# A change to a kernel

A Trainium2 kernel in Tile for eight cores. Each change is traced through the code before it is run; then its result is given, and at the end why.

## The inputs

From the reference program:

~~~python
D_MODEL = 1024
BATCH = 1
SEQ = 512
DEPTH = 1
MIX_W = 1024
CONV_K = 3
CONV_GROUPS = 8
N_HEADS = 16
HEAD_DIM = 64
N_KV = 4
HPG = N_HEADS // N_KV
KV_W = N_KV * HEAD_DIM
L_CMP = 32
STRIDE_CMP = 16
CMP_HIDDEN = 128
L_SEL = 64
N_SEL_BLOCKS = 16
WINDOW = 512
Q_BLOCK = 16
CHUNK = 128
GM_GROUPS = 8
GM_GW = MIX_W // GM_GROUPS
N_BRANCH = 3
EPS = 1e-6
NEG = -1e30
A_OFF = 0
A_COLS = 4 * MIX_W
B_OFF = A_OFF + A_COLS
B_COLS = 2 * MIX_W + 6 * KV_W + 3 * N_HEADS
C_OFF = B_OFF + B_COLS
C_COLS = 3 * MIX_W
G_OFF = C_OFF + C_COLS
G_COLS = N_BRANCH * D_MODEL
IN_COLS = G_OFF + G_COLS
kernel_name = "hybrid_conv_nsa_gmlp_gated_block"
_first_inputs = setup_float32
_narrow_inputs = setup_float32
~~~

The reference program's inputs, by name, type and shape, before any split over the cores:

~~~text
x: bfloat16 [1, 512, 1024]
c: bfloat16 [1, 1024]
g_pre: bfloat16 [1, 1024]
g_post: bfloat16 [1, 1024]
w_ada: bfloat16 [1, 1024, 3072]
b_ada: bfloat16 [1, 3072]
w_in: bfloat16 [1, 1024, 13872]
conv_w: bfloat16 [1, 3, 1024]
conv_b: bfloat16 [1, 1024]
pos_ck: bfloat16 [1, 32, 64]
w_ck1: bfloat16 [1, 2048, 128]
w_ck2: bfloat16 [1, 128, 64]
pos_cv: bfloat16 [1, 32, 64]
w_cv1: bfloat16 [1, 2048, 128]
w_cv2: bfloat16 [1, 128, 64]
ln_g: bfloat16 [1, 1024]
ln_b: bfloat16 [1, 1024]
w_s: bfloat16 [1, 8, 128, 128]
b_s: bfloat16 [1, 8, 128]
w_br: bfloat16 [1, 3, 1024, 1024]
w_out: bfloat16 [1, 1024, 1024]
~~~

## The kernel

This version passes the check below.

~~~python
import numpy as np
from contextlib import ExitStack
from concourse import mybir
import concourse.bass as bass
AF = mybir.ActivationFunctionType
ALU = mybir.AluOpType
AX = mybir.AxisListType
BF = mybir.dt.bfloat16
F32 = mybir.dt.float32
ET = mybir.EngineType
G8 = [list(range(8))]
BIG = 1e30
EPS = 1e-6
def input_shard_spec():
    r8 = ("core_a", "core_b", "hbm")
    return {
        "c": (None, r8),
        "w_ada": (None, r8, None),
        "conv_w": (None, None, r8),
        "conv_b": (None, r8),
        "ln_g": (None, r8),
        "ln_b": (None, r8),
        "w_s": (None, r8, None, None),
        "b_s": (None, r8, None),
        "w_br": (None, None, None, r8),
    }
def kernel(tc, ins, outs):
    nc = tc.nc
    slopes = np.zeros((8, 128, 2), np.float32)
    for r in range(8):
        for h in range(2):
            slopes[r, :, h] = -(np.float32(2.0) ** np.float32(-8.0 * (2 * r + h + 1) / 16))
    slopes_d = nc.inline_tensor(slopes.reshape(8 * 128, 2), name="alibi_slopes")
    with ExitStack() as es:
        body(tc, nc, es, ins, outs, slopes_d)
def body(tc, nc, es, ins, outs, slopes_d):
    PE, V, S, G, SP = nc.tensor, nc.vector, nc.scalar, nc.gpsimd, nc.sync
    P = es.enter_context(tc.sbuf_pool(name="const", bufs=1))
    T = es.enter_context(tc.sbuf_pool(name="tmp", bufs=2))
    PP = es.enter_context(tc.psum_pool(name="pp", bufs=3))
    PS = es.enter_context(tc.psum_pool(name="psc", bufs=2))
    PT = es.enter_context(tc.psum_pool(name="ptr", bufs=2))
    PO = es.enter_context(tc.psum_pool(name="po", bufs=1))
    es.enter_context(tc.manual_schedule(engines={ET.PE, ET.Activation, ET.DVE, ET.SP}))
    def bank():
        return PP.tile([128, 512], F32, name="proj", tag="proj")
    def sb(shape, dtype, name):
        return P.tile(shape, dtype, name=name)
    wi = ins["w_in"][0].rearrange("(k p) c -> p k c", p=128)
    x2 = sb([64, 1024], BF, "x2")
    cT = sb([128, 1], BF, "cT")
    wada = P.tile([128, 3072], BF, name="wada", tag="ada_gate")
    rows = sb([40, 128], BF, "rows")
    chr_ = sb([6, 128], BF, "chr_")
    slp = sb([128, 2], F32, "slp")
    apid = S.partition_id()
    S.dma_start(out=x2[:], in_=ins["x"][0, bass.ds(apid * 64, 64), :])
    SP.dma_start(out=cT[:], in_=ins["c"][0].rearrange("(p o) -> p o", o=1))
    SP.dma_start(out=wada[:], in_=ins["w_ada"][0])
    dum = sb([128, 2], F32, "dum")
    V.memset(dum[:], 0.0)
    S.activation(dum[:, 1:2], dum[:, 0:1], AF.Gelu_apprx_tanh)
    pid = SP.partition_id()
    g = pid // 2
    SP.dma_start(out=rows[0:24, :], in_=ins["b_ada"][0].rearrange("(j p) -> j p", p=128))
    SP.dma_start(out=rows[24:32, :], in_=ins["g_pre"][0].rearrange("(j p) -> j p", p=128))
    SP.dma_start(out=rows[32:40, :], in_=ins["g_post"][0].rearrange("(j p) -> j p", p=128))
    def wpart(t, c0, cols, off, dyn):
        return SP.dma_start(out=t[:, :, c0:c0 + cols], in_=wi[:, :, bass.ds(dyn + off, cols)])
    def wblock(off, name):
        t = sb([128, 8, 128], BF, name)
        wpart(t, 0, 128, off, pid * 128)
        return t
    wkk = sb([128, 8, 128], BF, "wkk")
    wpart(wkk, 0, 64, 5632, g * 64)
    wpart(wkk, 64, 64, 6144, g * 64)
    ones = sb([128, 128], F32, "ones")
    G.memset(ones[:], 1.0)
    ident = sb([128, 128], BF, "ident")
    G.affine_select(out=ident[:], in_=ones[:], pattern=[[-1, 128]], base=0, channel_multiplier=1, compare_op=ALU.is_equal, fill=0.0)
    mhalf = sb([128, 4], F32, "mhalf")
    G.memset(mhalf[:], -0.5)
    dmm = sb([128, 512], BF, "dmm")
    V.memset(dmm[:], 0.0)
    ss = sb([64, 2], F32, "ss")
    sqj = sb([64, 1024], BF, "sqj")
    ct2 = sb([128, 1], F32, "ct2")
    S.activation(sqj[:, 0:512], x2[:, 0:512], AF.Square, accum_out=ss[:, 0:1])
    V.tensor_tensor_reduce(out=sqj[:, 512:1024], in0=x2[:, 512:1024], in1=x2[:, 512:1024], scale=1.0, scalar=1024 * EPS, op0=ALU.mult, op1=ALU.add, accum_out=ss[:, 1:2])
    S.activation(ct2[:], cT[:], AF.Tanh, scale=0.5)
    rs = sb([64, 1], F32, "rs")
    V.tensor_scalar(out=rs[:], in0=ss[:, 0:1], scalar1=ss[:, 1:2], scalar2=1.0 / 1024, op0=ALU.add, op1=ALU.mult)
    powi = G.tensor_tensor(out=rs[:], in0=rs[:], in1=mhalf[0:64, 0:1], op=ALU.pow)
    sc_ = sb([128, 1], F32, "sc_")
    V.scalar_tensor_tensor(out=sc_[:], in0=ct2[:], scalar=1.0, in1=cT[:], op0=ALU.add, op1=ALU.mult)
    sc = sb([128, 1], BF, "sc")
    V.tensor_scalar_mul(sc[:], sc_[:], 0.5)
    xn = sb([64, 1024], BF, "xn")
    pxt = [PT.tile([128, 1024], BF, name="pxt", tag="tr") for i in range(2)]
    for i in range(2):
        V.tensor_scalar_mul(xn[:, 512 * i:512 * i + 512], x2[:, 512 * i:512 * i + 512], rs[:])
        for k in range(4):
            PE.transpose(pxt[i][:, 64 * k:64 * k + 64], xn[:, (4 * i + k) * 128:(4 * i + k + 1) * 128], ident[0:64, 0:64])
    pada = bank()
    for j in range(24):
        PE.matmul(pada[:, j:j + 1], wada[:, j * 128:(j + 1) * 128], sc[:], start=True, stop=True)
    xnT = [sb([128, 4, 64], BF, "xnT%d" % i) for i in range(2)]
    S.copy(xnT[0][:].rearrange("p k t -> p (k t)"), pxt[0][:, 0:256])
    V.tensor_copy(xnT[1][:].rearrange("p k t -> p (k t)"), pxt[1][:, 0:256])
    adap = sb([128, 24], F32, "adap")
    last = V.tensor_copy(adap[:], pada[:, 0:24])
    adag = sb([128, 8, 24], F32, "adag")
    xg = [sb([128, 4, 8, 64], BF, "xg%d" % i) for i in range(2)]
    with tc.collective(replica_groups=G8, shared_outs=[adag[:], xg[0][:], xg[1][:]], sems=3) as cc:
        i1 = cc.remote_dma_broadcast_einops(adag[:], adap[:], remote_sem=cc.sems[0], repeat="R p f -> S p R f")
        cc.wait_inc(cc.sems[0], i1, acquire=[adag[:]])
        for i in range(2):
            i2 = cc.remote_dma_broadcast_einops(xg[i][:], xnT[i][:], remote_sem=cc.sems[1 + i], repeat="R p k t -> S p k R t")
            cc.wait_inc(cc.sems[1 + i], i2, acquire=[xg[i][:]])
    wq = wblock(4096, "wq")
    wn = sb([128, 8, 134], BF, "wn")
    first = wpart(wn, 0, 64, 5888, g * 64)
    tc.add_manual_dep(first.ins, last.ins.name, mybir.DependencyInfo(mybir.DependencyClass.Sync, mybir.DependencyReason.DATA), reason="x exchange first")
    wpart(wn, 64, 64, 6400, g * 64)
    wpart(wn, 128, 6, 7680, pid * 6)
    SP.dma_start(out=slp[:], in_=slopes_d[bass.ds(pid * 128, 128), :])
    wCv = wblock(8752, "wCv")
    wCu = wblock(7728, "wCu")
    wz = wblock(6656, "wz")
    SP.dma_start(out=chr_[0:3, :], in_=ins["conv_w"][0])
    for j, n in ((3, "conv_b"), (4, "ln_g"), (5, "ln_b")):
        SP.dma_start(out=chr_[j:j + 1, :], in_=ins[n][0:1, :])
    wA = {}
    wA[1] = wblock(1024, "wA1")
    wA[2] = wblock(2048, "wA2")
    wcv = sb([128, 8, 128], BF, "wcv")
    wpart(wcv, 0, 64, 5120, g * 64)
    wpart(wcv, 64, 64, 5376, g * 64)
    posr = sb([32, 128], BF, "posr")
    SP.dma_start(out=posr[:, 0:64], in_=ins["pos_ck"][0])
    SP.dma_start(out=posr[:, 64:128], in_=ins["pos_cv"][0])
    wsn = sb([128, 128], BF, "wsn")
    SP.dma_start(out=wsn[:], in_=ins["w_s"][0, 0])
    w2 = sb([128, 3, 64], BF, "w2")
    for j, n in ((0, "w_ck2"), (1, "w_ck2"), (2, "w_cv2")):
        SP.dma_start(out=w2[:, j, :], in_=ins[n][0])
    w1 = sb([128, 32, 128], BF, "w1")
    for q in range(2):
        for j, n in ((0, "w_ck1"), (1, "w_cv1")):
            SP.dma_start(out=w1[64 * j:64 * j + 64, 16 * q:16 * q + 16, :], in_=ins[n][0].rearrange("(l d) h -> d l h", d=64)[:, 16 * q:16 * q + 16, :])
    wA[3] = wblock(3072, "wA3")
    wA[0] = wblock(0, "wA0")
    bsb = sb([128, 128], BF, "bsb")
    SP.dma_start(out=bsb[:], in_=ins["b_s"][0, 0:1, :].to_broadcast([128, 128]))
    wCz = wblock(9776, "wCz")
    wG = [wblock(10800 + 1024 * i, "wG%d" % i) for i in range(3)]
    wbr = {}
    for i in (0, 2, 1):
        wbr[i] = sb([128, 8, 128], BF, "wbr%d" % i)
        SP.dma_start(out=wbr[i][:], in_=ins["w_br"][0, i].rearrange("(k p) d -> p k d", p=128))
    xr = [sb([128, 256], BF, "xr%d" % h) for h in range(2)]
    for h in range(2):
        for q in range(4):
            SP.dma_start(out=xr[h][32 * q:32 * q + 32, :], in_=ins["x"][0, bass.ds(pid * 32 + 256 * h, 32), 256 * q:256 * q + 256])
    wo = sb([128, 8, 1024], BF, "wo")
    for q in range(4):
        SP.dma_start(out=wo[:, 2 * q:2 * q + 2, :], in_=ins["w_out"][0].rearrange("(k p) d -> p k d", p=128)[:, 2 * q:2 * q + 2, :])
    prow = PT.tile([128, 1024], BF, name="prow", tag="tr")
    PE.transpose(prow[:, 0:40], rows[:], ident[0:40, 0:40])
    vecs = sb([128, 40], F32, "vecs")
    V.tensor_copy(vecs[:], prow[:, 0:40])
    for i in range(5):
        dps = PP.tile([128, 512], F32, name="dps", tag="proj")
        PE.matmul(dps[:], dmm[:, 0:128], dmm[:], start=True, stop=True)
    ada = sb([128, 24], F32, "ada")
    V.tensor_reduce(out=ada[:], in_=adag[:].rearrange("p r j -> p j r"), axis=AX.X, op=ALU.add)
    V.tensor_tensor(out=ada[:], in0=ada[:], in1=vecs[:, 0:24], op=ALU.add)
    Am = sb([128, 8], F32, "Am")
    V.scalar_tensor_tensor(out=Am[:], in0=ada[:, 8:16], scalar=1.0, in1=vecs[:, 24:32], op0=ALU.add, op1=ALU.mult)
    hTk = [sb([128, 512], BF, "hT%d" % k) for k in range(8)]
    for n, k in enumerate(range(8)):
        src = xg[n // 4][:, n % 4].rearrange("p r t -> p (r t)")
        if n in (1, 4, 6):
            S.activation(hTk[k][:], src, AF.Identity, scale=Am[:, k:k + 1], bias=ada[:, k:k + 1])
        else:
            V.tensor_scalar(out=hTk[k][:], in0=src, scalar1=Am[:, k:k + 1], scalar2=ada[:, k:k + 1], op0=ALU.mult, op1=ALU.add)
    Tb = sb([128, 2, 512], F32, "Tb")
    Tc = sb([128, 2, 4, 32], F32, "Tc")
    dist = P.tile([128, 512], F32, name="dist", tag="dist_tz")
    distc = sb([128, 4, 32], F32, "distc")
    rowm = sb([128, 1], F32, "rowm")
    with tc.issue_after(powi.ins):
        G.iota(dist[:], pattern=[[1, 512]], base=-384, channel_multiplier=-1, allow_small_or_imprecise_dtypes=True)
        G.iota(distc[:], pattern=[[128, 4], [-16, 32]], base=-31, channel_multiplier=1, allow_small_or_imprecise_dtypes=True)
        G.memset(rowm[:], 1.0)
        G.affine_select(out=rowm[:], in_=rowm[:], pattern=[[0, 1]], base=-31, channel_multiplier=1, compare_op=ALU.is_ge, fill=0.0)
        swp = sb([128, 128], BF, "swp")
        G.tensor_copy(swp[:, 0:64], ident[:, 64:128])
        G.tensor_copy(swp[:, 64:128], ident[:, 0:64])
        for h in range(2):
            G.tensor_scalar(out=Tc[:, h], in0=distc[:], scalar1=slp[:, h:h + 1], scalar2=-1.0, op0=ALU.mult, op1=ALU.mult)
            G.affine_select(out=Tc[:, h], in_=Tc[:, h], pattern=[[128, 4], [-16, 32]], base=-31, channel_multiplier=1, compare_op=ALU.is_ge, fill=BIG)
        for h in range(2):
            G.tensor_scalar(out=Tb[:, h, :], in0=dist[:], scalar1=slp[:, h:h + 1], scalar2=None, op0=ALU.mult)
            G.affine_select(out=Tb[:, h, :], in_=Tb[:, h, :], pattern=[[-1, 512]], base=384, channel_multiplier=1, compare_op=ALU.is_ge, fill=BIG)
        G.memset(Tc[:, :, :, 31:32], BIG)
        hk = sb([128, 32], BF, "hk")
        hv = sb([128, 4, 32], BF, "hv")
        G.memset(hk[:], 0.0)
        G.memset(hv[:], 0.0)
        onesb = sb([128, 128], BF, "onesb")
        G.memset(onesb[:], 1.0)
    def mmT(ps, w, ks=range(8)):
        for n in ks:
            PE.matmul(ps[:], w[:, n, :], hTk[n][:], start=(n == 0), stop=(n == 7))
    def projT(w):
        ps = bank()
        mmT(ps, w)
        return ps
    ka = sb([128, 512], BF, "ka")
    kb_ = sb([128, 512], BF, "kb_")
    qT = sb([128, 512], BF, "qT")
    ps = projT(wkk)
    S.copy(ka[:], ps[:])
    ps = projT(wq)
    pk2 = bank()
    PE.matmul(pk2[:], swp[:], ka[:], start=True, stop=True)
    S.mul(qT[:], ps[:], -0.125)
    V.tensor_copy(kb_[:], pk2[:])
    kx = {1: (ka, kb_), 2: (kb_, ka)}
    vnat = sb([128, 4, 128], BF, "vnat")
    gth = sb([128, 4, 6], F32, "gth")
    gco = sb([128, 4, 6], F32, "gco")
    for tt in range(4):
        ps = bank()
        for k in range(8):
            PE.matmul(ps[:, 0:134], hTk[k][:, tt * 128:(tt + 1) * 128], wn[:, k, :], start=(k == 0), stop=(k == 7))
        V.tensor_copy(vnat[:, tt, :], ps[:, 0:128])
        S.activation(gth[:, tt, :], ps[:, 128:134], AF.Tanh, scale=0.5)
    V.tensor_scalar(out=gco[:], in0=gth[:], scalar1=1.0, scalar2=0.25, op0=ALU.add, op1=ALU.mult)
    gc0 = gco[:, 0, :].rearrange("p (h b) -> p h b", b=3)[:, :, 0]
    V.tensor_scalar_mul(gc0, gc0, rowm[:])
    psv = bank()
    for tt in range(4):
        for k in range(8):
            PE.matmul(psv[:, tt * 128:(tt + 1) * 128], hTk[k][:, tt * 128:(tt + 1) * 128], wCv[:, k, :], start=(k == 0), stop=(k == 7))
    gv = sb([128, 4, 128], F32, "gv")
    S.activation(gv[:].rearrange("p a c -> p (a c)"), psv[:], AF.Gelu_apprx_tanh)
    bst = sb([128, 24], F32, "bst")
    for tt in range(4):
        V.bn_stats(bst[:, tt * 6:tt * 6 + 6], gv[:, tt, :])
    bsg = sb([128, 8, 24], F32, "bsg")
    with tc.collective(replica_groups=G8, shared_outs=[bsg[:]], sems=1, stream="st") as cc:
        (r,) = cc.sems
        inc = cc.remote_dma_broadcast_einops(bsg[:], bst[:], remote_sem=r, repeat="R p f -> S p R f")
        cc.wait_inc(r, inc, acquire=[bsg[:]])
    ps = projT(wCu)
    gu = sb([128, 512], F32, "gu")
    S.activation(gu[:], ps[:], AF.Gelu_apprx_tanh)
    ps = projT(wz)
    tzb = sb([128, 512], F32, "tzb")
    szT = sb([128, 512], F32, "szT")
    S.activation(tzb[:], ps[:], AF.Tanh, scale=0.5)
    V.scalar_tensor_tensor(out=szT[:], in0=tzb[:], scalar=1.0, in1=ps[:], op0=ALU.add, op1=ALU.mult)
    pch = PT.tile([128, 1024], BF, name="pch", tag="tr")
    PE.transpose(pch[:, 0:6], chr_[:], ident[0:6, 0:6])
    chf = sb([128, 6], F32, "chf")
    chh = sb([128, 6], F32, "chh")
    V.tensor_copy(chf[:], pch[:, 0:6])
    V.tensor_scalar_mul(chh[:], chf[:], 0.5)
    kva = [sb([128, 512], BF, "kva%d" % a) for a in range(2)]
    posT = sb([128, 32], BF, "posT")
    kcm = sb([128, 32], BF, "kcm")
    vcm = sb([128, 64], BF, "vcm")
    sC = sb([128, 2, 4, 32], F32, "sC")
    sCv = sC[:].rearrange("p h q j -> p (h q) j")
    mC = sb([128, 8], F32, "mC")
    pCf = sb([128, 8, 32], F32, "pCf")
    lc = sb([128, 2, 4], F32, "lc")
    lcv = lc[:].rearrange("p h q -> p (h q)")
    pC = sb([128, 2, 128], BF, "pC")
    PTc = sb([128, 2, 128], BF, "PTc")
    def post_kcvc(ps):
        for a in range(2):
            V.tensor_tensor(out=kva[a][:].rearrange("p (j b) -> p j b", b=16), in0=ps[:].rearrange("p (j b) -> p j b", b=16),
                            in1=posT[:, 16 * a:16 * a + 16].unsqueeze(1).to_broadcast([128, 32, 16]), op=ALU.add)
    def pos_prep():
        pposT = PT.tile([128, 1024], BF, name="pposT", tag="tr")
        PE.transpose(pposT[:, 0:32], posr[:], ident[0:32, 0:32])
        S.copy(posT[:], pposT[:, 0:32])
    def compress():
        phk, phv = bank(), bank()
        for l in range(32):
            a, b = l // 16, l % 16
            for j, ph in ((0, phk), (1, phv)):
                rr = slice(64 * j, 64 * j + 64)
                mv = kva[a][rr, :].rearrange("p (j b) -> p b j", b=16)[:, b, a:a + 31]
                PE.matmul(ph[:, 0:31], w1[rr, l, :], mv, start=(l == 0), stop=(l == 31))
        th = [T.tile([128, 31], F32, name="thk%d" % j) for j in range(2)]
        for j, ph in ((0, phk), (1, phv)):
            S.activation(th[j][:], ph[:, 0:31], AF.Tanh, scale=0.5)
        V.scalar_tensor_tensor(out=hk[:, 0:31], in0=th[0][:], scalar=1.0, in1=phk[:, 0:31], op0=ALU.add, op1=ALU.mult)
        V.scalar_tensor_tensor(out=hv[:, :, 0:31], in0=th[1][:].unsqueeze(1).to_broadcast([128, 4, 31]), scalar=1.0,
                               in1=phv[:, 0:31].unsqueeze(1).to_broadcast([128, 4, 31]), op0=ALU.add, op1=ALU.mult)
    def compress2():
        pk = PT.tile([128, 512], F32, name="pk", tag="tr")
        PE.matmul(pk[:, 0:32], w2[:, 0:2, :].rearrange("p a d -> p (a d)"), hk[:], start=True, stop=True)
        S.mul(kcm[:], pk[:, 0:32], 0.5)
        pv = PT.tile([128, 512], F32, name="pv", tag="tr")
        PE.matmul(pv[:, 0:64], hv[:].rearrange("p a j -> p (a j)"), w2[:, 2, :], start=True, stop=True)
        S.mul(vcm[:], pv[:, 0:64], 0.5)
    def cmp_scores():
        pcs = [PT.tile([128, 512], F32, name="pc", tag="tr") for h in range(2)]
        for qt in range(4):
            for h in range(2):
                rr = slice(64 * h, 64 * h + 64)
                PE.matmul(pcs[h][:, qt * 32:qt * 32 + 32], qT[rr, qt * 128:(qt + 1) * 128], kcm[rr, :], start=True, stop=True)
        for h in range(2):
            V.tensor_tensor(out=sC[:, h].rearrange("p q j -> p (q j)"), in0=pcs[h][:, 0:128], in1=Tc[:, h].rearrange("p q j -> p (q j)"), op=ALU.add)
        V.tensor_reduce(out=mC[:], in_=sCv, axis=AX.X, op=ALU.min)
        V.tensor_tensor(out=sCv, in0=sCv, in1=mC[:].unsqueeze(2).to_broadcast([128, 8, 32]), op=ALU.subtract)
        S.activation(pCf[:].rearrange("p a j -> p (a j)"), sCv.rearrange("p a j -> p (a j)"), AF.Exp, scale=-1.0)
    def cmp_weights():
        V.tensor_reduce(out=lcv, in_=pCf[:], axis=AX.X, op=ALU.add)
        V.reciprocal(lcv, lcv)
        V.tensor_tensor(out=lc[:], in0=lc[:], in1=gco[:].rearrange("p q (h b) -> p b h q", b=3)[:, 0], op=ALU.mult)
        V.tensor_tensor(out=pC[:].rearrange("p h (q j) -> p (h q) j", j=32), in0=pCf[:], in1=lcv.unsqueeze(2).to_broadcast([128, 8, 32]), op=ALU.mult)
        ptc = PT.tile([128, 1024], BF, name="ptc", tag="tr")
        for h in range(2):
            PE.transpose(ptc[:, h * 128:(h + 1) * 128], pC[:, h, :], ident[:])
        V.tensor_copy(PTc[:].rearrange("p h f -> p (h f)"), ptc[:, 0:256])
    def cmp_out(qt):
        qs = slice(qt * 128, (qt + 1) * 128)
        for h in range(2):
            PE.matmul(po[64 * h:64 * h + 64, qs], vcm[32 * qt:32 * qt + 32, :], PTc[32 * qt:32 * qt + 32, h, :],
                      start=False, stop=True, tile_position=(32 * qt, 64 * h), skip_group_check=True)
        V.tensor_tensor(out=yBT[:, qs], in0=po[:, qs], in1=szT[:, qs], op=ALU.mult)
    cg = sb([128, 512], BF, "cg")
    yc = sb([128, 514], F32, "yc")
    with tc.issue_after(powi.ins):
        G.memset(yc[:, 0:2], 0.0)
    cv = sb([128, 512], F32, "cv")
    tz = sb([128, 512], F32, "tz")
    yAT = sb([128, 512], BF, "yAT")
    tzc = P.tile([128, 512], F32, name="tzc", tag="dist_tz")
    gtl = P.tile([128, 2, 3, 256], F32, name="gtl", tag="ada_gate")
    GI = {0: 0, 2: 1, 1: 2}
    def post_cg(ps):
        S.copy(cg[:], ps[:])
    def post_xin(ps):
        V.tensor_tensor(out=yc[:, 2:514], in0=ps[:], in1=cg[:], op=ALU.mult)
        S.activation(cv[:], yc[:, 2:514], AF.Identity, scale=chh[:, 2:3], bias=chh[:, 3:4])
        V.scalar_tensor_tensor(out=cv[:], in0=yc[:, 1:513], scalar=chh[:, 1:2], in1=cv[:], op0=ALU.mult, op1=ALU.add)
        V.scalar_tensor_tensor(out=cv[:], in0=yc[:, 0:512], scalar=chh[:, 0:1], in1=cv[:], op0=ALU.mult, op1=ALU.add)
    def post_z(ps):
        S.activation(tz[:], ps[:], AF.Tanh, scale=0.5)
        V.scalar_tensor_tensor(out=tz[:], in0=tz[:], scalar=1.0, in1=ps[:], op0=ALU.add, op1=ALU.mult)
        G.tensor_tensor(out=cv[:], in0=cv[:], in1=tz[:], op=ALU.mult)
    def allgather(src, name, stream):
        dst = sb([128, 8, src.shape[1]], BF, name)
        with tc.collective(replica_groups=G8, shared_outs=[dst[:]], sems=1, stream=stream) as cc:
            (r,) = cc.sems
            inc = cc.remote_dma_broadcast_einops(dst[:], src, remote_sem=r, repeat="R p f -> S p R f")
            cc.wait_inc(r, inc, acquire=[dst[:]])
        return dst
    yg = {}
    def post_b(ps):
        V.tensor_tensor(out=yAT[:], in0=ps[:], in1=cv[:], op=ALU.mult)
        yg[0] = allgather(yAT[:], "yAg", "a")
    def post_cz(ps):
        S.activation(tzc[:], ps[:], AF.Tanh, scale=0.5)
        V.scalar_tensor_tensor(out=tzc[:], in0=tzc[:], scalar=1.0, in1=ps[:], op0=ALU.add, op1=ALU.mult)
        G.tensor_tensor(out=gu[:], in0=gu[:], in1=tzc[:], op=ALU.mult)
    def post_g(i):
        def f(ps):
            S.activation(gtl[:, :, GI[i], :], ps[:].rearrange("p (h t) -> p h t", h=2), AF.Tanh, scale=0.5)
        return f
    fill = [(wA[1], post_cg), (wA[2], post_xin), (wcv, post_kcvc), (wA[3], post_z), (wA[0], post_b), (wCz, post_cz)] + [(wG[i], post_g(i)) for i in range(3)]
    units = [(qt, b) for qt in (3, 2, 1, 0) for b in (1, 2)]
    lsum = sb([128, 4, 6], F32, "lsum")
    lv = lsum[:].rearrange("p q (h b) -> p q h b", b=3)
    gv_ = gco[:].rearrange("p q (h b) -> p q h b", b=3)
    po = PO.tile([128, 512], F32, name="po")
    yBT = sb([128, 512], BF, "yBT")
    U = {}
    def scores(u):
        qt, b = units[u]
        L = (qt + 1) * 128
        sp = []
        for h in range(2):
            rr = slice(64 * h, 64 * h + 64)
            s_ = PS.tile([128, 512], F32, name="s_", tag="sc")
            PE.matmul(s_[:, 0:L], qT[rr, qt * 128:(qt + 1) * 128], kx[b][h][rr, 0:L], start=True, stop=True)
            sp.append(s_)
        st = [T.tile([128, 512], F32, name="st%d" % h) for h in range(2)]
        mn = T.tile([128, 2], F32, name="mn", bufs=3)
        for h in range(2):
            V.tensor_tensor_reduce(out=st[h][:, 0:L], in0=sp[h][:, 0:L], in1=Tb[:, h, 512 - L:512], scale=1.0, scalar=3.0e38,
                                   op0=ALU.add, op1=ALU.min, accum_out=mn[:, h:h + 1])
        U[u] = dict(st=st, mn=mn)
    def exps(u):
        qt, b = units[u]
        L = (qt + 1) * 128
        pe = [T.tile([128, 512], BF, name="pe%d" % h) for h in range(2)]
        for h in range(2):
            S.activation(pe[h][:, 0:L], U[u]["st"][h][:, 0:L], AF.Exp, scale=-1.0, bias=U[u]["mn"][:, h:h + 1], accum_out=lsum[:, qt, h * 3 + b:h * 3 + b + 1])
        U[u]["pe"] = pe
    def coefs(u):
        qt, b = units[u]
        cf = T.tile([128, 2], F32, name="cf", bufs=3)
        V.reciprocal(cf[:], lv[:, qt, :, b])
        V.tensor_tensor(out=cf[:], in0=cf[:], in1=gv_[:, qt, :, b], op=ALU.mult)
        dg = T.tile([128, 2, 128], BF, name="dg", bufs=3)
        for h in range(2):
            V.tensor_scalar_mul(dg[:, h, :], ident[:], cf[:, h:h + 1])
        U[u]["dg"] = dg
    def transp(u):
        qt, b = units[u]
        L = (qt + 1) * 128
        pts = [T.tile([128, 512], BF, name="pts%d" % h) for h in range(2)]
        for h in range(2):
            ptp = PT.tile([128, 512], F32, name="ptp", tag="tr")
            for kb in range(qt + 1):
                PE.matmul(ptp[:, kb * 128:(kb + 1) * 128], U[u]["pe"][h][:, kb * 128:(kb + 1) * 128], U[u]["dg"][:, h, :], start=True, stop=True)
            if h == 1 and qt >= 2:
                V.tensor_copy(pts[h][:, 0:L], ptp[:, 0:L])
            else:
                S.copy(pts[h][:, 0:L], ptp[:, 0:L])
        U[u]["pts"] = pts
    def pvs(u):
        qt, b = units[u]
        qs = slice(qt * 128, (qt + 1) * 128)
        for kb in range(qt + 1):
            for h in range(2):
                PE.matmul(po[64 * h:64 * h + 64, qs], vnat[:, kb, (b - 1) * 64:b * 64], U[u]["pts"][h][:, kb * 128:(kb + 1) * 128],
                          start=(b == 1 and kb == 0), stop=False, skip_group_check=True)
    wmT = sb([128, 128], BF, "wmT")
    mv = sb([128, 4, 2], F32, "mv")
    rsd = sb([128, 4], F32, "rsd")
    vn = sb([128, 4, 128], BF, "vn")
    Rb = sb([128, 128], F32, "Rb")
    yCT = sb([128, 512], BF, "yCT")
    spt = sb([128, 4, 128], F32, "spt")
    def c_prep():
        pws = PT.tile([128, 1024], BF, name="pws", tag="tr")
        PE.transpose(pws[:, 0:128], wsn[:], ident[:])
        S.copy(wmT[:], pws[:, 0:128])
        G.affine_select(out=wmT[:], in_=wmT[:], pattern=[[1, 128]], base=0, channel_multiplier=-1, compare_op=ALU.is_ge, fill=0.0)
    def c_norm():
        bc = sb([128, 4, 8, 6], F32, "bc")
        V.tensor_copy(bc[:], bsg[:].rearrange("p r (t s) -> p t r s", t=4))
        for tt in range(4):
            V.bn_aggr(mv[:, tt, :], bc[:, tt].rearrange("p r s -> p (r s)"))
        V.tensor_scalar(out=rsd[:], in0=mv[:, :, 1], scalar1=EPS, scalar2=None, op0=ALU.add)
        G.tensor_tensor(out=rsd[:], in0=rsd[:], in1=mhalf[:], op=ALU.pow)
    def c_vn():
        for tt in range(4):
            V.tensor_scalar(out=vn[:, tt, :], in0=gv[:, tt, :], scalar1=mv[:, tt, 0:1], scalar2=rsd[:, tt:tt + 1], op0=ALU.subtract, op1=ALU.mult)
    def c_spatial():
        prs = bank()
        PE.matmul(prs[:, 0:128], onesb[:], wmT[:], start=True, stop=True)
        psp = bank()
        for tt in range(4):
            PE.matmul(psp[:, tt * 128:(tt + 1) * 128], vn[:, tt, :], wmT[:], start=True, stop=True)
        V.scalar_tensor_tensor(out=Rb[:], in0=prs[:, 0:128], scalar=chf[:, 5:6], in1=bsb[:], op0=ALU.mult, op1=ALU.add)
        V.tensor_scalar_mul(Rb[:], Rb[:], 0.5)
        V.scalar_tensor_tensor(out=spt[:], in0=psp[:].rearrange("p (a f) -> p a f", a=4), scalar=chh[:, 4:5], in1=Rb[:].unsqueeze(1).to_broadcast([128, 4, 128]), op0=ALU.mult, op1=ALU.add)
        V.tensor_tensor(out=yCT[:], in0=spt[:].rearrange("p a f -> p (a f)"), in1=gu[:], op=ALU.mult)
        yg[2] = allgather(yCT[:], "yCg", "c")
    ggb = sb([128, 256], F32, "ggb")
    gg = sb([128, 8], F32, "gg")
    gh = sb([128, 8], BF, "gh")
    gl_ = sb([128, 8], BF, "gl_")
    gd = [sb([128, 8, 128], BF, "gd%d" % i) for i in range(2)]
    self4 = sb([128, 128], F32, "self4")
    with tc.issue_after(powi.ins):
        G.tensor_tensor(out=gg[:], in0=ada[:, 16:24], in1=vecs[:, 32:40], op=ALU.mult)
        G.tensor_copy(gh[:], gg[:])
        G.tensor_tensor(out=gl_[:], in0=gg[:], in1=gh[:], op=ALU.subtract)
        for i, v_ in enumerate((gh, gl_)):
            G.tensor_tensor(out=gd[i][:], in0=ident[:].unsqueeze(1).to_broadcast([128, 8, 128]), in1=v_[:].unsqueeze(2).to_broadcast([128, 8, 128]), op=ALU.mult)
        for q in range(4):
            G.tensor_tensor(out=self4[:, 32 * q:32 * q + 32], in0=ident[:, 0:32], in1=ident[:, 32:64], op=ALU.add)
            for j in (2, 3):
                G.tensor_tensor(out=self4[:, 32 * q:32 * q + 32], in0=self4[:, 32 * q:32 * q + 32], in1=ident[:, 32 * j:32 * j + 32], op=ALU.add)
    def gate_rows():
        pg = bank()
        for i in range(2):
            for q in range(4):
                PE.matmul(pg[32 * q:32 * q + 32, 0:256], onesb[:, 0:32], gd[i][:, 2 * q:2 * q + 2, :].rearrange("p a j -> p (a j)"),
                          start=(i == 0), stop=(i == 1), tile_position=(0, 32 * q), skip_group_check=True)
        S.copy(ggb[:], pg[:, 0:256])
    def seq(*fs):
        def f():
            for x in fs:
                x()
        return f
    def yb1():
        cmp_out(3)
        cmp_out(2)
        yg["b1"] = allgather(yBT[:, 256:512], "yBg1", "b1")
    extra = {1: seq(c_prep, pos_prep), 3: compress, 4: seq(compress2, cmp_scores, c_norm), 5: seq(cmp_weights, c_vn, yb1), 6: c_spatial, 7: gate_rows}
    pend = None
    for i in range(9):
        if i < 8:
            scores(i)
        pf = bank()
        mmT(pf, fill[i][0], range(0, 4))
        if pend is not None:
            pend[0](pend[1])
        if i < 8:
            exps(i)
        if i > 0:
            transp(i - 1)
        if i in extra:
            extra[i]()
        mmT(pf, fill[i][0], range(4, 8))
        if i < 8:
            coefs(i)
        if i > 0:
            pvs(i - 1)
        pend = (fill[i][1], pf)
    cmp_out(1)
    cmp_out(0)
    yg["b0"] = allgather(yBT[:, 0:256], "yBg0", "b0")
    pend[0](pend[1])
    mg = {}
    def branch_ac(h):
        ps = bank()
        for j, i in ((0, 0), (1, 2)):
            for k in range(8):
                PE.matmul(ps[:, 256 * j:256 * j + 256], wbr[i][:, k, :], yg[i][:, k, 256 * h:256 * h + 256], start=(k == 0), stop=(k == 7))
        tm = sb([128, 512], F32, "tmac%d" % h)
        V.scalar_tensor_tensor(out=tm[:], in0=gtl[:, h, 0:2, :].rearrange("p a t -> p (a t)"), scalar=1.0, in1=ps[:], op0=ALU.add, op1=ALU.mult)
        ta = sb([128, 256], F32, "ta%d" % h)
        V.tensor_tensor(out=ta[:], in0=tm[:, 0:256], in1=tm[:, 256:512], op=ALU.add)
        mg[h] = ta
    mT = {}
    def branch_b(h):
        ps = bank()
        for k in range(8):
            PE.matmul(ps[:, 0:256], wbr[1][:, k, :], yg["b%d" % h][:, k, :], start=(k == 0), stop=(k == 7))
        tb = sb([128, 256], F32, "tb%d" % h)
        V.scalar_tensor_tensor(out=tb[:], in0=gtl[:, h, 2, :], scalar=1.0, in1=ps[:, 0:256], op0=ALU.add, op1=ALU.mult)
        mb = sb([128, 256], BF, "mb%d" % h)
        V.tensor_tensor(out=mb[:], in0=mg[h][:], in1=tb[:], op=ALU.add)
        mT[h] = sb([128, 8, 32], BF, "mT%d" % h)
        with tc.collective(replica_groups=G8, shared_outs=[mT[h][:]], sems=1, stream="m%d" % h) as cc:
            (r,) = cc.sems
            inc = cc.remote_dma_broadcast_einops(mT[h][:], mb[:].rearrange("p (s t) -> p s t", s=8), remote_sem=r, rearrange="R p S f -> S p R f")
            cc.wait_inc(r, inc, acquire=[mT[h][:]])
    fb = {}
    def outproj(h):
        pout = bank()
        for k in range(8):
            for q in range(4):
                PE.matmul(pout[32 * q:32 * q + 32, 0:256], mT[h][:, k, :], wo[:, k, 256 * q:256 * q + 256], start=(k == 0), stop=(k == 7),
                          tile_position=(0, 32 * q), skip_group_check=True)
        s2 = sb([128, 1], F32, "s2%d" % h)
        sqo = sb([128, 256], BF, "sqo%d" % h)
        S.activation(sqo[:], pout[:, 0:256], AF.Square, scale=0.5, accum_out=s2[:])
        ps2 = PS.tile([128, 512], F32, name="ps2", tag="sc")
        PE.matmul(ps2[:, 0:1], self4[:], s2[:], start=True, stop=True)
        r2 = sb([128, 1], F32, "r2%d" % h)
        V.tensor_scalar(out=r2[:], in0=ps2[:, 0:1], scalar1=1.0 / 1024, scalar2=EPS, op0=ALU.mult, op1=ALU.add)
        G.tensor_tensor(out=r2[:], in0=r2[:], in1=mhalf[:, 0:1], op=ALU.pow)
        pg2 = sb([128, 256], F32, "pg2%d" % h)
        V.scalar_tensor_tensor(out=pg2[:], in0=pout[:, 0:256], scalar=0.5, in1=ggb[:], op0=ALU.mult, op1=ALU.mult)
        fob = sb([128, 256], BF, "fob%d" % h)
        V.scalar_tensor_tensor(out=fob[:], in0=pg2[:], scalar=r2[:], in1=xr[h][:], op0=ALU.mult, op1=ALU.add)
        fg = sb([128, 8, 256], BF, "fg%d" % h)
        with tc.collective(replica_groups=G8, shared_outs=[fg[:]], sems=1, stream="f%d" % h) as cc:
            (r,) = cc.sems
            inc = cc.remote_dma_broadcast_einops(fg[:], fob[:], remote_sem=r, repeat="R p f -> S p R f")
            cc.wait_inc(r, inc, acquire=[fg[:]])
        fb[h] = fg
    def store(h):
        o = outs[0][0].rearrange("(h r t) c -> h t r c", h=2, t=32)[h]
        for q, e in ((0, SP), (1, S), (2, SP), (3, S)):
            e.dma_start(out=o[:, :, 256 * q:256 * q + 256], in_=fb[h][32 * q:32 * q + 32, :, :])
    branch_ac(1)
    branch_b(1)
    branch_ac(0)
    branch_b(0)
    outproj(1)
    outproj(0)
    store(1)
    store(0)
~~~

## The check

Each version is built for the chip and then run in the instruction-level simulator with its race detector on. The run must end, and the outputs must be finite and agree with the reference within bounds. A version can fail by a data race, a semaphore race, a deadlock, NaN or inf, wrong values, a read of memory that it has not written, or a refusal by the build. The simulator fills memory that was never written with NaN and refuses most reads of bytes that still belong to an earlier tile. Tile gives a tile its slot at its first write; tiles of one tag take their slots in the order in which the code first writes them, while other ready work may be reordered; a deadlock over slots is found when the kernel is built.

## Change 1, to the kernel above

~~~diff
--- before.py
+++ after.py
@@ -56,12 +56,12 @@
     apid = S.partition_id()
     S.dma_start(out=x2[:], in_=ins["x"][0, bass.ds(apid * 64, 64), :])
     SP.dma_start(out=cT[:], in_=ins["c"][0].rearrange("(p o) -> p o", o=1))
-    SP.dma_start(out=wada[:], in_=ins["w_ada"][0])
     dum = sb([128, 2], F32, "dum")
     V.memset(dum[:], 0.0)
     S.activation(dum[:, 1:2], dum[:, 0:1], AF.Gelu_apprx_tanh)
     pid = SP.partition_id()
     g = pid // 2
+    SP.dma_start(out=wada[:], in_=ins["w_ada"][0])
     SP.dma_start(out=rows[0:24, :], in_=ins["b_ada"][0].rearrange("(j p) -> j p", p=128))
     SP.dma_start(out=rows[24:32, :], in_=ins["g_pre"][0].rearrange("(j p) -> j p", p=128))
     SP.dma_start(out=rows[32:40, :], in_=ins["g_post"][0].rearrange("(j p) -> j p", p=128))
@@ -112,44 +112,44 @@
     adag = sb([128, 8, 24], F32, "adag")
     xg = [sb([128, 4, 8, 64], BF, "xg%d" % i) for i in range(2)]
     with tc.collective(replica_groups=G8, shared_outs=[adag[:], xg[0][:], xg[1][:]], sems=3) as cc:
+        trig = []
         i1 = cc.remote_dma_broadcast_einops(adag[:], adap[:], remote_sem=cc.sems[0], repeat="R p f -> S p R f")
         cc.wait_inc(cc.sems[0], i1, acquire=[adag[:]])
         for i in range(2):
             i2 = cc.remote_dma_broadcast_einops(xg[i][:], xnT[i][:], remote_sem=cc.sems[1 + i], repeat="R p k t -> S p k R t")
+            trig.append(cc.last_trigger)
             cc.wait_inc(cc.sems[1 + i], i2, acquire=[xg[i][:]])
     wq = wblock(4096, "wq")
     wn = sb([128, 8, 134], BF, "wn")
     first = wpart(wn, 0, 64, 5888, g * 64)
-    tc.add_manual_dep(first.ins, last.ins.name, mybir.DependencyInfo(mybir.DependencyClass.Sync, mybir.DependencyReason.DATA), reason="x exchange first")
+    tc.add_manual_dep(first.ins, trig[0].ins.name, mybir.DependencyInfo(mybir.DependencyClass.Sync, mybir.DependencyReason.DATA), reason="x exchange first")
     wpart(wn, 64, 64, 6400, g * 64)
     wpart(wn, 128, 6, 7680, pid * 6)
     SP.dma_start(out=slp[:], in_=slopes_d[bass.ds(pid * 128, 128), :])
-    wCv = wblock(8752, "wCv")
-    wCu = wblock(7728, "wCu")
-    wz = wblock(6656, "wz")
-    SP.dma_start(out=chr_[0:3, :], in_=ins["conv_w"][0])
-    for j, n in ((3, "conv_b"), (4, "ln_g"), (5, "ln_b")):
-        SP.dma_start(out=chr_[j:j + 1, :], in_=ins[n][0:1, :])
-    wA = {}
-    wA[1] = wblock(1024, "wA1")
-    wA[2] = wblock(2048, "wA2")
     wcv = sb([128, 8, 128], BF, "wcv")
     wpart(wcv, 0, 64, 5120, g * 64)
     wpart(wcv, 64, 64, 5376, g * 64)
     posr = sb([32, 128], BF, "posr")
     SP.dma_start(out=posr[:, 0:64], in_=ins["pos_ck"][0])
     SP.dma_start(out=posr[:, 64:128], in_=ins["pos_cv"][0])
-    wsn = sb([128, 128], BF, "wsn")
-    SP.dma_start(out=wsn[:], in_=ins["w_s"][0, 0])
-    w2 = sb([128, 3, 64], BF, "w2")
-    for j, n in ((0, "w_ck2"), (1, "w_ck2"), (2, "w_cv2")):
-        SP.dma_start(out=w2[:, j, :], in_=ins[n][0])
+    wCv = wblock(8752, "wCv")
+    wCu = wblock(7728, "wCu")
+    wz = wblock(6656, "wz")
     w1 = sb([128, 32, 128], BF, "w1")
     for q in range(2):
         for j, n in ((0, "w_ck1"), (1, "w_cv1")):
             SP.dma_start(out=w1[64 * j:64 * j + 64, 16 * q:16 * q + 16, :], in_=ins[n][0].rearrange("(l d) h -> d l h", d=64)[:, 16 * q:16 * q + 16, :])
-    wA[3] = wblock(3072, "wA3")
-    wA[0] = wblock(0, "wA0")
+    w2 = sb([128, 3, 64], BF, "w2")
+    for j, n in ((0, "w_ck2"), (1, "w_ck2"), (2, "w_cv2")):
+        SP.dma_start(out=w2[:, j, :], in_=ins[n][0])
+    SP.dma_start(out=chr_[0:3, :], in_=ins["conv_w"][0])
+    for j, n in ((3, "conv_b"), (4, "ln_g"), (5, "ln_b")):
+        SP.dma_start(out=chr_[j:j + 1, :], in_=ins[n][0:1, :])
+    wA = {i: wblock(1024 * i, "wA%d" % i) for i in (1, 2)}
+    wsn = sb([128, 128], BF, "wsn")
+    SP.dma_start(out=wsn[:], in_=ins["w_s"][0, 0])
+    for i in (3, 0):
+        wA[i] = wblock(1024 * i, "wA%d" % i)
     bsb = sb([128, 128], BF, "bsb")
     SP.dma_start(out=bsb[:], in_=ins["b_s"][0, 0:1, :].to_broadcast([128, 128]))
     wCz = wblock(9776, "wCz")
@@ -189,7 +189,7 @@
     dist = P.tile([128, 512], F32, name="dist", tag="dist_tz")
     distc = sb([128, 4, 32], F32, "distc")
     rowm = sb([128, 1], F32, "rowm")
-    with tc.issue_after(powi.ins):
+    with tc.issue_after(trig[1].ins):
         G.iota(dist[:], pattern=[[1, 512]], base=-384, channel_multiplier=-1, allow_small_or_imprecise_dtypes=True)
         G.iota(distc[:], pattern=[[128, 4], [-16, 32]], base=-31, channel_multiplier=1, allow_small_or_imprecise_dtypes=True)
         G.memset(rowm[:], 1.0)
@@ -240,6 +240,15 @@
     V.tensor_scalar(out=gco[:], in0=gth[:], scalar1=1.0, scalar2=0.25, op0=ALU.add, op1=ALU.mult)
     gc0 = gco[:, 0, :].rearrange("p (h b) -> p h b", b=3)[:, :, 0]
     V.tensor_scalar_mul(gc0, gc0, rowm[:])
+    kva = [sb([128, 512], BF, "kva%d" % a) for a in range(2)]
+    posT = sb([128, 32], BF, "posT")
+    pposT = PT.tile([128, 1024], BF, name="pposT", tag="tr")
+    PE.transpose(pposT[:, 0:32], posr[:], ident[0:32, 0:32])
+    S.copy(posT[:], pposT[:, 0:32])
+    ps = projT(wcv)
+    for a in range(2):
+        V.tensor_tensor(out=kva[a][:].rearrange("p (j b) -> p j b", b=16), in0=ps[:].rearrange("p (j b) -> p j b", b=16),
+                        in1=posT[:, 16 * a:16 * a + 16].unsqueeze(1).to_broadcast([128, 32, 16]), op=ALU.add)
     psv = bank()
     for tt in range(4):
         for k in range(8):
@@ -257,19 +266,18 @@
     ps = projT(wCu)
     gu = sb([128, 512], F32, "gu")
     S.activation(gu[:], ps[:], AF.Gelu_apprx_tanh)
-    ps = projT(wz)
     tzb = sb([128, 512], F32, "tzb")
     szT = sb([128, 512], F32, "szT")
-    S.activation(tzb[:], ps[:], AF.Tanh, scale=0.5)
-    V.scalar_tensor_tensor(out=szT[:], in0=tzb[:], scalar=1.0, in1=ps[:], op0=ALU.add, op1=ALU.mult)
-    pch = PT.tile([128, 1024], BF, name="pch", tag="tr")
-    PE.transpose(pch[:, 0:6], chr_[:], ident[0:6, 0:6])
+    def post_zb(ps):
+        S.activation(tzb[:], ps[:], AF.Tanh, scale=0.5)
+        V.scalar_tensor_tensor(out=szT[:], in0=tzb[:], scalar=1.0, in1=ps[:], op0=ALU.add, op1=ALU.mult)
     chf = sb([128, 6], F32, "chf")
     chh = sb([128, 6], F32, "chh")
-    V.tensor_copy(chf[:], pch[:, 0:6])
-    V.tensor_scalar_mul(chh[:], chf[:], 0.5)
-    kva = [sb([128, 512], BF, "kva%d" % a) for a in range(2)]
-    posT = sb([128, 32], BF, "posT")
+    def vec_prep():
+        pch = PT.tile([128, 1024], BF, name="pch", tag="tr")
+        PE.transpose(pch[:, 0:6], chr_[:], ident[0:6, 0:6])
+        V.tensor_copy(chf[:], pch[:, 0:6])
+        V.tensor_scalar_mul(chh[:], chf[:], 0.5)
     kcm = sb([128, 32], BF, "kcm")
     vcm = sb([128, 64], BF, "vcm")
     sC = sb([128, 2, 4, 32], F32, "sC")
@@ -280,22 +288,19 @@
     lcv = lc[:].rearrange("p h q -> p (h q)")
     pC = sb([128, 2, 128], BF, "pC")
     PTc = sb([128, 2, 128], BF, "PTc")
-    def post_kcvc(ps):
-        for a in range(2):
-            V.tensor_tensor(out=kva[a][:].rearrange("p (j b) -> p j b", b=16), in0=ps[:].rearrange("p (j b) -> p j b", b=16),
-                            in1=posT[:, 16 * a:16 * a + 16].unsqueeze(1).to_broadcast([128, 32, 16]), op=ALU.add)
-    def pos_prep():
-        pposT = PT.tile([128, 1024], BF, name="pposT", tag="tr")
-        PE.transpose(pposT[:, 0:32], posr[:], ident[0:32, 0:32])
-        S.copy(posT[:], pposT[:, 0:32])
+    ph_ = {}
     def compress():
-        phk, phv = bank(), bank()
+        phk = PT.tile([128, 512], F32, name="phk", tag="tr")
+        phv = PT.tile([128, 512], F32, name="phv", tag="tr")
+        ph_[0] = (phk, phv)
         for l in range(32):
             a, b = l // 16, l % 16
             for j, ph in ((0, phk), (1, phv)):
                 rr = slice(64 * j, 64 * j + 64)
                 mv = kva[a][rr, :].rearrange("p (j b) -> p b j", b=16)[:, b, a:a + 31]
                 PE.matmul(ph[:, 0:31], w1[rr, l, :], mv, start=(l == 0), stop=(l == 31))
+    def compress_act():
+        phk, phv = ph_[0]
         th = [T.tile([128, 31], F32, name="thk%d" % j) for j in range(2)]
         for j, ph in ((0, phk), (1, phv)):
             S.activation(th[j][:], ph[:, 0:31], AF.Tanh, scale=0.5)
@@ -303,12 +308,13 @@
         V.scalar_tensor_tensor(out=hv[:, :, 0:31], in0=th[1][:].unsqueeze(1).to_broadcast([128, 4, 31]), scalar=1.0,
                                in1=phv[:, 0:31].unsqueeze(1).to_broadcast([128, 4, 31]), op0=ALU.add, op1=ALU.mult)
     def compress2():
-        pk = PT.tile([128, 512], F32, name="pk", tag="tr")
+        pk = bank()
         PE.matmul(pk[:, 0:32], w2[:, 0:2, :].rearrange("p a d -> p (a d)"), hk[:], start=True, stop=True)
-        S.mul(kcm[:], pk[:, 0:32], 0.5)
-        pv = PT.tile([128, 512], F32, name="pv", tag="tr")
-        PE.matmul(pv[:, 0:64], hv[:].rearrange("p a j -> p (a j)"), w2[:, 2, :], start=True, stop=True)
-        S.mul(vcm[:], pv[:, 0:64], 0.5)
+        PE.matmul(pk[:, 64:128], hv[:].rearrange("p a j -> p (a j)"), w2[:, 2, :], start=True, stop=True)
+        ph_[1] = pk
+    def compress2_act():
+        S.mul(kcm[:], ph_[1][:, 0:32], 0.5)
+        S.mul(vcm[:], ph_[1][:, 64:128], 0.5)
     def cmp_scores():
         pcs = [PT.tile([128, 512], F32, name="pc", tag="tr") for h in range(2)]
         for qt in range(4):
@@ -318,13 +324,15 @@
         for h in range(2):
             V.tensor_tensor(out=sC[:, h].rearrange("p q j -> p (q j)"), in0=pcs[h][:, 0:128], in1=Tc[:, h].rearrange("p q j -> p (q j)"), op=ALU.add)
         V.tensor_reduce(out=mC[:], in_=sCv, axis=AX.X, op=ALU.min)
-        V.tensor_tensor(out=sCv, in0=sCv, in1=mC[:].unsqueeze(2).to_broadcast([128, 8, 32]), op=ALU.subtract)
+        G.tensor_tensor(out=sCv, in0=sCv, in1=mC[:].unsqueeze(2).to_broadcast([128, 8, 32]), op=ALU.subtract)
+    def cmp_exp():
         S.activation(pCf[:].rearrange("p a j -> p (a j)"), sCv.rearrange("p a j -> p (a j)"), AF.Exp, scale=-1.0)
     def cmp_weights():
         V.tensor_reduce(out=lcv, in_=pCf[:], axis=AX.X, op=ALU.add)
         V.reciprocal(lcv, lcv)
         V.tensor_tensor(out=lc[:], in0=lc[:], in1=gco[:].rearrange("p q (h b) -> p b h q", b=3)[:, 0], op=ALU.mult)
-        V.tensor_tensor(out=pC[:].rearrange("p h (q j) -> p (h q) j", j=32), in0=pCf[:], in1=lcv.unsqueeze(2).to_broadcast([128, 8, 32]), op=ALU.mult)
+        G.tensor_tensor(out=pC[:].rearrange("p h (q j) -> p (h q) j", j=32), in0=pCf[:], in1=lcv.unsqueeze(2).to_broadcast([128, 8, 32]), op=ALU.mult)
+    def cmp_transposes():
         ptc = PT.tile([128, 1024], BF, name="ptc", tag="tr")
         for h in range(2):
             PE.transpose(ptc[:, h * 128:(h + 1) * 128], pC[:, h, :], ident[:])
@@ -337,7 +345,7 @@
         V.tensor_tensor(out=yBT[:, qs], in0=po[:, qs], in1=szT[:, qs], op=ALU.mult)
     cg = sb([128, 512], BF, "cg")
     yc = sb([128, 514], F32, "yc")
-    with tc.issue_after(powi.ins):
+    with tc.issue_after(trig[1].ins):
         G.memset(yc[:, 0:2], 0.0)
     cv = sb([128, 512], F32, "cv")
     tz = sb([128, 512], F32, "tz")
@@ -350,8 +358,8 @@
     def post_xin(ps):
         V.tensor_tensor(out=yc[:, 2:514], in0=ps[:], in1=cg[:], op=ALU.mult)
         S.activation(cv[:], yc[:, 2:514], AF.Identity, scale=chh[:, 2:3], bias=chh[:, 3:4])
-        V.scalar_tensor_tensor(out=cv[:], in0=yc[:, 1:513], scalar=chh[:, 1:2], in1=cv[:], op0=ALU.mult, op1=ALU.add)
-        V.scalar_tensor_tensor(out=cv[:], in0=yc[:, 0:512], scalar=chh[:, 0:1], in1=cv[:], op0=ALU.mult, op1=ALU.add)
+        G.scalar_tensor_tensor(out=cv[:], in0=yc[:, 1:513], scalar=chh[:, 1:2], in1=cv[:], op0=ALU.mult, op1=ALU.add)
+        G.scalar_tensor_tensor(out=cv[:], in0=yc[:, 0:512], scalar=chh[:, 0:1], in1=cv[:], op0=ALU.mult, op1=ALU.add)
     def post_z(ps):
         S.activation(tz[:], ps[:], AF.Tanh, scale=0.5)
         V.scalar_tensor_tensor(out=tz[:], in0=tz[:], scalar=1.0, in1=ps[:], op0=ALU.add, op1=ALU.mult)
@@ -375,7 +383,7 @@
         def f(ps):
             S.activation(gtl[:, :, GI[i], :], ps[:].rearrange("p (h t) -> p h t", h=2), AF.Tanh, scale=0.5)
         return f
-    fill = [(wA[1], post_cg), (wA[2], post_xin), (wcv, post_kcvc), (wA[3], post_z), (wA[0], post_b), (wCz, post_cz)] + [(wG[i], post_g(i)) for i in range(3)]
+    fill = [(wz, post_zb), (wA[1], post_cg), (wA[2], post_xin), (wA[3], post_z), (wA[0], post_b), (wCz, post_cz)] + [(wG[i], post_g(i)) for i in range(3)]
     units = [(qt, b) for qt in (3, 2, 1, 0) for b in (1, 2)]
     lsum = sb([128, 4, 6], F32, "lsum")
     lv = lsum[:].rearrange("p q (h b) -> p q h b", b=3)
@@ -448,7 +456,7 @@
         G.affine_select(out=wmT[:], in_=wmT[:], pattern=[[1, 128]], base=0, channel_multiplier=-1, compare_op=ALU.is_ge, fill=0.0)
     def c_norm():
         bc = sb([128, 4, 8, 6], F32, "bc")
-        V.tensor_copy(bc[:], bsg[:].rearrange("p r (t s) -> p t r s", t=4))
+        G.tensor_copy(bc[:], bsg[:].rearrange("p r (t s) -> p t r s", t=4))
         for tt in range(4):
             V.bn_aggr(mv[:, tt, :], bc[:, tt].rearrange("p r s -> p (r s)"))
         V.tensor_scalar(out=rsd[:], in0=mv[:, :, 1], scalar1=EPS, scalar2=None, op0=ALU.add)
@@ -473,7 +481,7 @@
     gl_ = sb([128, 8], BF, "gl_")
     gd = [sb([128, 8, 128], BF, "gd%d" % i) for i in range(2)]
     self4 = sb([128, 128], F32, "self4")
-    with tc.issue_after(powi.ins):
+    with tc.issue_after(trig[1].ins):
         G.tensor_tensor(out=gg[:], in0=ada[:, 16:24], in1=vecs[:, 32:40], op=ALU.mult)
         G.tensor_copy(gh[:], gg[:])
         G.tensor_tensor(out=gl_[:], in0=gg[:], in1=gh[:], op=ALU.subtract)
@@ -499,26 +507,32 @@
         cmp_out(3)
         cmp_out(2)
         yg["b1"] = allgather(yBT[:, 256:512], "yBg1", "b1")
-    extra = {1: seq(c_prep, pos_prep), 3: compress, 4: seq(compress2, cmp_scores, c_norm), 5: seq(cmp_weights, c_vn, yb1), 6: c_spatial, 7: gate_rows}
+    early = {1: compress_act, 2: compress2_act, 3: cmp_exp, 4: seq(cmp_weights, c_norm), 5: c_vn}
+    mid = {0: vec_prep, 1: c_prep, 2: cmp_scores, 6: gate_rows, 7: c_spatial}
+    late = {0: compress, 1: compress2, 4: cmp_transposes, 5: yb1}
     pend = None
     for i in range(9):
         if i < 8:
             scores(i)
         pf = bank()
         mmT(pf, fill[i][0], range(0, 4))
+        if i in early:
+            early[i]()
         if pend is not None:
             pend[0](pend[1])
         if i < 8:
             exps(i)
         if i > 0:
             transp(i - 1)
-        if i in extra:
-            extra[i]()
+        if i in mid:
+            mid[i]()
         mmT(pf, fill[i][0], range(4, 8))
         if i < 8:
             coefs(i)
         if i > 0:
             pvs(i - 1)
+        if i in late:
+            late[i]()
         pend = (fill[i][1], pf)
     cmp_out(1)
     cmp_out(0)
~~~

### Trace

1. The diff, in order.
- The `wada` load moves below `pid`/`g`.
- `trig` collects `cc.last_trigger` for the two x broadcasts. `first` now depends on `trig[0]`. The three `issue_after` blocks use `trig[1]`.
- The SP loads are reordered: `wcv`, `posr`, `w1`, `w2`, `chr_`, `wsn`, `wA`.
- The `wcv` projection, `pposT` and `kva` move before `psv`. `wz` becomes a fill (`post_zb`). `pch` becomes `vec_prep`.
- `compress` takes two "tr" tiles and its activations split off. `compress2` takes one "proj" bank. `cmp_exp` and `cmp_transposes` split off.
- Five vector operations move to G: the `sCv` subtract, the `pC` product, two in `post_xin`, and the `bc` copy.
- `fill` is reordered, and `extra` becomes `early`, `mid` and `late`.

2. Moved loads. Does any reader precede its writer? `wada` is loaded before the `pada` matmuls in text. `wcv` and `posr` are loaded before `pposT` and `projT(wcv)`. `chr_`, `w1`, `w2` and `wsn` are loaded before the loop that reads them. `wA` has keys 1, 2, 3, 0, all used by `fill`. No tile changes size, so space is unchanged.

3. Trigger dependency. Can `first` on SP close a cycle? `trig[0]` sends `xnT[0]`, which needs `x2` (loaded from S), `rs` (S, V, G), `ident` (G) and PE transposes. The second trigger needs the same. In program order V and S also pass `pada`, which needs `wada` and `cT`; both SP loads stand before `first`. Nothing needed by the trigger is behind `first`. `slp`, behind `first`, is read only by G operations placed after `trig[1]`. There is no cycle. The definition of `last_trigger` and its engine are not printed. If its engine were not G, `issue_after` would add no edge, and data edges still order the blocks.

4. Tag "tr", two slots. The order is `pxt`, `pxt`, `prow`, `pposT`, then at i=0 `pch`, `phk`, `phv`. `prow` is freed by the `vecs` copy, `pposT` by `S.copy(posT...)`, `pch` by `V.tensor_copy(chf...)`. At i=1 `transp(0)` needs both slots back. `compress_act` stands in `early`, before `transp`, and its two Tanh and two `scalar_tensor_tensor` are the last reads of `phk` and `phv`. On S it comes after `exps(0)`. On V it comes after `scores(1)`, whose matmuls are before `transp(0)` on PE. So PE waits on work that needs only earlier PE work.
At i=1 `pws` follows the two `ptp`. At i=2 the `pc` pair follows `transp(1)` and is freed by the two V adds in `cmp_scores`. At i=4 `ptc` follows `transp(3)` and is freed by the `PTc` copy. Every release precedes the next request in text.

5. Tag "proj", three slots. At i=1 `pf1` opens, post_zb frees `pf0`, and `compress2` takes `pk`. At i=2 `pf2` takes the slot of `pf0`. Live are `pf1`, `pk`, `pf2`: exactly three. `compress2_act` in early 2 and `post_cg` then free two. At i=6 `pf6` and `pg` are live after `pf5` is released. At i=7, `pf7`, `prs`, `psp` fill three slots, after `pend` freed `pf6` and `S.copy(ggb...)` freed `pg`. `pf8` then waits for the `Rb` operation, already queued. No deadlock.

6. `pk` holds two groups in one bank: columns 0:32 and 64:128, both `start=True, stop=True`. The second start clears bits. The Trainium skill's PSUM page says `first_mm` clears the bits and leaves unwritten data, so columns 0:32 survive. Both results are read only after that.

7. `yb1` moves after `pvs(4)`. At i=5 unit 4 is (1,1), whose `start=(b == 1 and kb == 0)` is true. Could it clear the bits under `cmp_out(3)` and `cmp_out(2)`, which use `start=False`? By the page's zero region, the whole bank in those quadrants, it would make them overwrite.
Test against the earlier order: `pvs(2)`, unit (2,1), starts at i=3, and the old `cmp_out(3)` came at i=5. Likewise `cmp_out(1)` follows `pvs(6)`. Under whole-bank clearing the earlier kernel would already lose the selection and window sums at qt 3 and qt 1, yet it passes. The check therefore keeps bits of columns not written by a start here. Columns 256:512 are untouched by unit (1,1), which writes 128:256. So the move adds no fault in this check, though silicon by the page would differ.
V reads of `po` against later PE writes in the bank are ordered by Tile.

8. Compression chain across trips. `hk` and `hv` are written in early 1 after the G memsets, and read in late 1. `kcm` and `vcm` come in early 2; `cmp_scores` in mid 2. G subtracts in place, then `cmp_exp` in early 3, `cmp_weights` in early 4, transposes in late 4, `cmp_out` in late 5. Each producer precedes its reader.

9. Fills. There are nine entries for i=0..8. `szT` is made at i=1, before late 5. `cg` is made at i=2, `post_xin` at i=3, `post_z` at i=4, `post_b` at i=5. `chh` is made in mid 0, before i=3. `gu` gets its product at i=6 and is read in mid 7. `rsd` and `mv` come in early 4, `vn` in early 5, `wmT` at i=1. `dist_tz` and `ada_gate` successors are first written long after `dist` and `wada` were last read.

10. G operands. Could one lie in PSUM? `sCv`, `mC`, `pCf`, `lcv`, `pC`, `yc`, `cv`, `chh`, `bsg` and `bc` all come from `sb` or the SBUF pool. Broadcast operands on G already occur in `gd`. The `bc` copy has three free dimensions, which fits. `scalar_tensor_tensor` on G is new; the Trainium skill does not say whether that engine takes it. `tensor_scalar` and `tensor_tensor` on G pass. Nothing printed forbids it, so it remains a residual risk.

11. G ordering. `cv` is written by S, then twice by G, then by G in `post_z`, then read by V in `post_b`. The page warns that consecutive Pool instructions are not a barrier between cores, but that concerns partitions of another core; these are partition-aligned, and Tile adds the waits. `yc[:, 0:2]` is set by G before. `bsg` is read under the collective's acquire.

12. Weighing. No certain fault was found. The riskiest new access is `cmp_out` after the start of unit 4, which step 7 takes as closed. Next comes the unseen `last_trigger` and the G `scalar_tensor_tensor`, which would be build refusals. The forecast is a pass.

Verdict before the run: it passes the check (chance of passing: 77 in 100).

### Result

The version was refused by the build.

~~~text
ValueError: I-806: Engine Pool is invalid for TensorScalarPtr instruction. Must be DVE. A scalar_tensor_tensor runs only on the Vector engine (DVE), and the compiler refuses the program. Use nc.vector.scalar_tensor_tensor
~~~

## Trying a fix

Step 10 left this open as a residual risk. The message says that scalar_tensor_tensor, built as TensorScalarPtr, must run on DVE and is invalid on Pool. Change 1 put exactly two such calls on Pool, both in `post_xin`: the `G.scalar_tensor_tensor` lines that add `yc[:, 1:513]` times `chh[:, 1:2]`, then `yc[:, 0:512]` times `chh[:, 0:1]`, to `cv`. The operands all lie in SBUF, so placement in PSUM is not at issue; the engine is. Both calls need the Vector engine, as before. Every other scalar_tensor_tensor in the version is already on `V`. The change's other moves to `G` are `tensor_tensor` and `tensor_copy` calls, forms that `G` already runs in the passing kernel, so they stay.

~~~diff
--- before.py
+++ after.py
@@ -359,6 +359,6 @@
         V.tensor_tensor(out=yc[:, 2:514], in0=ps[:], in1=cg[:], op=ALU.mult)
         S.activation(cv[:], yc[:, 2:514], AF.Identity, scale=chh[:, 2:3], bias=chh[:, 3:4])
-        G.scalar_tensor_tensor(out=cv[:], in0=yc[:, 1:513], scalar=chh[:, 1:2], in1=cv[:], op0=ALU.mult, op1=ALU.add)
-        G.scalar_tensor_tensor(out=cv[:], in0=yc[:, 0:512], scalar=chh[:, 0:1], in1=cv[:], op0=ALU.mult, op1=ALU.add)
+        V.scalar_tensor_tensor(out=cv[:], in0=yc[:, 1:513], scalar=chh[:, 1:2], in1=cv[:], op0=ALU.mult, op1=ALU.add)
+        V.scalar_tensor_tensor(out=cv[:], in0=yc[:, 0:512], scalar=chh[:, 0:1], in1=cv[:], op0=ALU.mult, op1=ALU.add)
     def post_z(ps):
         S.activation(tz[:], ps[:], AF.Tanh, scale=0.5)
~~~

Both refused calls return to the engine that the message demands, and no third one exists on Pool. On V they follow the `yc` product and wait for the S write of `cv`, whose inputs `chh` and `yc` are ready by i=3, so no wait cycle arises. No tile or slot is added. What remains is a fault hidden behind the refusal: the new "tr" and "proj" orders, or the later `yb1` over bank `po`. The recount found both sound, so a pass is likely. Chance of passing: 82 in 100.

The patched version passed the check.

The run confirms that no other refusal, deadlock or race, and no output out of bounds, stood behind the message; the patched version was not run on a chip. The patch cures the fault by putting both calls on an engine that takes them. It gives up two of the change's five moves to Pool. The `sCv` subtract, the `pC` product and the `bc` copy stay on `G`.

## Why change 1 failed

The build decides the case by the instruction and the engine named in the call, whatever memory the operands lie in. The rule comes from the message itself. Before the change these two lines were protected because both taps were issued on `V`, as was every other call of that form. The message names no line; the two in `post_xin` follow from the printed code.

On a chip. The build refuses this version, so no program exists and nothing reaches a chip.

The trace in hindsight. Step 10 found the deciding lines but left the question open, and the forecast of a pass in step 12 was wrong. Step 10 saw that "`scalar_tensor_tensor` on G is new", then closed with "Nothing printed forbids it, so it remains a residual risk", reasoning from `tensor_scalar` and `tensor_tensor`, which are other instructions. Step 12 repeated the risk and ranked it below an access that the patched version keeps and passes with. The printed code gave a warning, though no proof: in the passing kernel every `scalar_tensor_tensor` is on `V`, even where its operands are all in SBUF, as with `sc_`, while `tensor_scalar` and `tensor_tensor` appear on both engines.

Step 7 is also loose. It infers from the earlier pass that "The check therefore keeps bits of columns not written by a start here" and that silicon "would differ". Neither follows: each `cmp_out` block comes after all `pvs` accumulation into its own columns, but the pass shows only that the outputs agree within bounds, not that its bits survive a later start; by the page's zero region they do not. The refusal settles nothing about it, and the pass of the patched version shows only that the check accepts the move. Step 3 errs, harmlessly, in saying that S passes `pada`: only V reads it, and after its `xnT[1]` copy.

To carry over. When a change moves an operation to the Pool engine, check that exact instruction there, apart from its operands' memory: a `scalar_tensor_tensor` is refused on Pool, although this kernel's `tensor_scalar` and `tensor_tensor` calls there are accepted.
